# A change to a kernel

A Trainium2 kernel in Tile for eight cores. Each change is traced through the code before it is run; then its result is given, and at the end why.

## The inputs

From the reference program:

~~~python
D_MODEL = 2048
BATCH = 1
SEQ = 256
DEPTH = 2
CHUNK = 64
N_MIXERS = 2
N_LAYERS_A = (DEPTH + 1) // 2
N_LAYERS_B = DEPTH // 2
HEAD_DIM = 64
N_Q_HEADS = D_MODEL // HEAD_DIM
N_KV_HEADS = max(4, N_Q_HEADS // 8)
GQA_GROUP = N_Q_HEADS // N_KV_HEADS
WINDOW = 128
WIN_CHUNKS = WINDOW // CHUNK
QKV_WIDTH = (N_Q_HEADS + 2 * N_KV_HEADS) * HEAD_DIM
SGU_CHUNK = 128
SGU_WIDTH = D_MODEL
SGU_GROUPS = 16
SGU_GROUP_DIM = SGU_WIDTH // SGU_GROUPS
D_FF = -(-8 * D_MODEL // (3 * 256)) * 256
N_MOD = 6
EPS = 1e-6
NEG_INF = -1e30
kernel_name = "hybrid_swa_sink_gmlp_adaln_trunk"
_drawn_inputs = setup_float32
def setup_float32(seed: int = 0) -> dict:
    key = jax.random.key(0)
    ks = jax.random.split(key, 20)
    f32 = jnp.float32
    D = D_MODEL
    T = SGU_CHUNK
    nrm = lambda k, shape, s: jax.random.normal(k, shape, f32) * s
    return {
        "x": nrm(ks[0], (BATCH, SEQ, D), 1.0),
        "c": nrm(ks[1], (BATCH, D), 1.0),
        "w_ada": nrm(ks[2], (DEPTH, D, N_MOD * D), 0.5 * D ** -0.5),
        "b_ada": nrm(ks[3], (DEPTH, N_MOD * D), 0.02),
        "attn_w_qkv": nrm(ks[4], (N_LAYERS_A, D, QKV_WIDTH), D ** -0.5),
        "attn_q_gain": 1.0 + nrm(ks[5], (N_LAYERS_A, HEAD_DIM), 0.05),
        "attn_k_gain": 1.0 + nrm(ks[6], (N_LAYERS_A, HEAD_DIM), 0.05),
        "attn_sinks": nrm(ks[7], (N_LAYERS_A, N_Q_HEADS), 0.5),
        "attn_w_o": nrm(ks[8], (N_LAYERS_A, N_Q_HEADS * HEAD_DIM, D), (N_Q_HEADS * HEAD_DIM) ** -0.5),
        "sgu_w_in": nrm(ks[9], (N_LAYERS_B, D, 2 * SGU_WIDTH), D ** -0.5),
        "sgu_v_gain": 1.0 + nrm(ks[10], (N_LAYERS_B, SGU_WIDTH), 0.05),
        "sgu_w_s": nrm(ks[11], (N_LAYERS_B, SGU_GROUPS, T, T), T ** -0.5),
        "sgu_b_s": 1.0 + nrm(ks[12], (N_LAYERS_B, SGU_GROUPS, T), 0.05),
        "sgu_w_out": nrm(ks[13], (N_LAYERS_B, SGU_WIDTH, D), SGU_WIDTH ** -0.5),
        "ffn_w_gate": nrm(ks[14], (DEPTH, D, D_FF), D ** -0.5),
        "ffn_w_up": nrm(ks[15], (DEPTH, D, D_FF), D ** -0.5),
        "ffn_w_down": nrm(ks[16], (DEPTH, D_FF, D), D_FF ** -0.5),
    }
def setup_float32(seed=0):
    import zlib
    import numpy as np
    out = dict(_drawn_inputs(seed))
    spreads = {}
    factors = {'attn_q_gain': 8.0,
     'attn_k_gain': 8.0,
     'attn_sinks': 8.0,
     'sgu_v_gain': 6.197,
     'sgu_b_s': 5.385}
    for name, (base, spread) in spreads.items():
        noise = np.random.default_rng([zlib.crc32(name.encode()), seed]).standard_normal(out[name].shape)
        drawn = base * np.exp(spread * noise) if base else spread * noise
        out[name] = __import__('jax').numpy.asarray(drawn.astype(out[name].dtype))
    for name, factor in factors.items():
        out[name] = (out[name] * factor).astype(out[name].dtype)
    return out
def setup_inputs():
    return {k: jnp.asarray(v).astype(jnp.bfloat16) for k, v in setup_float32(0).items()}
~~~

## The kernel

This version passes the check below.

~~~python
import numpy as np
from concourse import mybir, bass
from concourse.masks import make_identity
R8 = ("core_a", "core_b", "hbm")
G = [list(range(8))]
BF = mybir.dt.bfloat16
F32 = mybir.dt.float32
AF = mybir.ActivationFunctionType
OP = mybir.AluOpType
AX = mybir.AxisListType
EPS = 1e-6
NEG = -1e30
def input_shard_spec():
    return {
        "x": (None, None, R8),
        "attn_sinks": (None, R8),
        "attn_w_o": (None, None, R8),
        "sgu_v_gain": (None, R8),
        "sgu_w_s": (None, R8, None, None),
        "sgu_b_s": (None, R8, None),
        "sgu_w_out": (None, None, R8),
        "ffn_w_gate": (None, None, R8),
        "ffn_w_up": (None, None, R8),
        "ffn_w_down": (None, R8, None),
    }
def _tables():
    p = np.arange(128)
    q = (p % 64)[:, None].astype(np.float64)
    c = np.arange(128)[None, :]
    d1 = np.abs(q + 64 - c)
    d2 = np.where(c < 64, np.abs(q - c), np.abs(q + 64 - (c - 64)))
    dist = np.concatenate([d1, d2], axis=1).astype(np.float32)
    cols = np.arange(16)[None, :]
    head = 4 * (cols // 2) + 2 * (cols % 2) + (p // 64)[:, None]
    slopes = (-(2.0 ** (-8.0 * (head + 1) / 32))).astype(np.float32)
    return dist, slopes
def kernel(tc, ins, outs):
    nc = tc.nc
    out = outs[0]
    x = ins["x"]
    dist_np, slopes_np = _tables()
    dist_d = nc.inline_tensor(dist_np, name="dist_tab")
    slope_d = nc.inline_tensor(slopes_np, name="slope_tab")
    pools = []
    def pool(*a, **k):
        cm = tc.tile_pool(*a, **k)
        p = cm.__enter__()
        pools.append(cm)
        return p
    cst = pool(name="cst", bufs=1)
    act = pool(name="act", bufs=1)
    wk = pool(name="wk", bufs=2)
    wts = pool(name="wts", bufs=1)
    ps = pool(name="ps", bufs=8, space=bass.MemoryType.PSUM)
    def bank(dtype=F32, name="bank"):
        n = 512 if dtype == F32 else 1024
        return ps.tile([128, n], dtype, tag="bank", name=name)
    ctx = tc.manual_schedule()
    ctx.__enter__()
    c_sb = cst.tile([16, 128], BF, name="c_sb")
    nc.scalar.dma_start(out=c_sb[:], in_=ins["c"][0, :].rearrange("(k p) -> k p", p=128))
    xo = cst.tile([128, 2, 256], BF, name="xo")
    nc.sync.dma_start(out=xo[:], in_=x[0, :, :].rearrange("(h p) f -> p h f", p=128))
    nc.scalar.preload_act_table_set("silu_and_others")
    wo = wts.tile([128, 16, 256], BF, tag="w8", bufs=6, name="wo")
    for q in range(2):
        nc.sync.dma_start(out=wo[:, 4 * q:4 * q + 4, :], in_=ins["attn_w_o"][0, 512 * q:512 * q + 512, :].rearrange("(k p) f -> p k f", p=128))
    pid = nc.sync.partition_id()
    last = []
    def wdma(o, i):
        d = nc.sync.dma_start(out=o, in_=i)
        last.append((d, 2 * int(np.prod(o.shape))))
        tot = 0
        for p, n in reversed(last):
            if tot >= 840000:
                tc.add_manual_dep(
                    d.ins, p.ins.name,
                    mybir.DependencyInfo(mybir.DependencyClass.Sync, mybir.DependencyReason.DATA),
                    reason="bounded load backlog",
                )
                break
            tot += n
        return d
    def w8(name):
        return wts.tile([128, 16, 256], BF, tag="w8", bufs=6, name=name)
    def load_part(t, c0, n, src, q, parts):
        kk = 16 // parts
        wdma(t[:, kk * q:kk * q + kk, c0:c0 + n], src[128 * kk * q:128 * kk * (q + 1), :].rearrange("(k p) f -> p k f", p=128))
    def load_half(t, c0, n, src, parts=4):
        for q in range(parts):
            load_part(t, c0, n, src, q, parts)
    wada = {}
    def load_ada(l, m):
        t = w8(f"ada{l}{m}")
        load_half(t, 0, 256, ins["w_ada"][l, :, bass.ds(pid * 256 + m * 2048, 256)])
        wada[l, m] = t
    load_ada(0, 1)
    ba_rows = cst.tile([24, 128], BF, name="ba_rows")
    for l in range(2):
        nc.sync.dma_start(
            out=ba_rows[12 * l:12 * l + 12, :],
            in_=ins["b_ada"][l, :].rearrange("(m r f) -> r m f", m=6, r=8)[bass.ds(pid, 1)].rearrange("o m (t p) -> (o m) t p", p=128),
        )
    slope = cst.tile([128, 2], F32, name="slope")
    nc.sync.dma_start(out=slope[:], in_=slope_d[:, bass.ds(pid * 2, 2)])
    load_ada(0, 0)
    wq = w8("wq")
    wkv = w8("wkv")
    wq_src = ins["attn_w_qkv"][0]
    load_half(wq, 0, 256, wq_src[:, bass.ds(pid * 256, 256)])
    kvh = pid // 2
    for cdst, base in ((0, 2048), (128, 2304)):
        load_half(wkv, cdst, 64, wq_src[:, bass.ds(kvh * 64 + base, 64)], 2)
    for q in (2, 3):
        load_part(wo, 0, 256, ins["attn_w_o"][0, :, :], q, 4)
    load_ada(0, 2)
    load_ada(0, 4)
    load_ada(0, 3)
    ident = cst.tile([128, 128], BF, name="ident")
    make_identity(nc, ident[:])
    ones = cst.tile([128, 128], BF, name="ones")
    nc.gpsimd.memset(ones[:], 1.0)
    mhalf = cst.tile([128, 1], F32, name="mhalf")
    nc.gpsimd.memset(mhalf[:], -0.5)
    half1 = cst.tile([128, 2], F32, name="half1")
    nc.gpsimd.memset(half1[:, 0:1], 0.5)
    nc.gpsimd.memset(half1[:, 1:2], 1.0)
    half5 = cst.tile([128, 1], F32, name="half5")
    nc.gpsimd.memset(half5[0:64, :], 0.5)
    nc.gpsimd.memset(half5[64:128, :], 1.0)
    epsb = cst.tile([128, 1], F32, name="epsb")
    nc.gpsimd.memset(epsb[:], EPS)
    wd = wts.tile([128, 6, 2048], BF, name="wd")
    nc.vector.memset(wd[0:64, 5, :], 0.0)
    ats = []
    for h in range(2):
        at = act.tile([128, 6, 128], BF, name=f"ffact{h}")
        nc.vector.memset(at[0:64, 5, :], 0.0)
        ats.append(at)
    identf = cst.tile([128, 128], F32, name="identf")
    nc.vector.tensor_copy(out=identf[:], in_=ident[:])
    blk = cst.tile([128, 128], BF, name="blk")
    nc.vector.memset(blk[:], 0.0)
    nc.vector.memset(blk[0:64, 0:64], 1.0 / 64)
    nc.vector.memset(blk[64:128, 64:128], 1.0 / 64)
    dist = cst.tile([128, 256], F32, name="dist")
    nc.gpsimd.dma_start(out=dist[:], in_=dist_d[:, :])
    sink_b = cst.tile([128, 2], BF, name="sink_b")
    gains_b = cst.tile([128, 2], BF, name="gains_b")
    for hh in range(2):
        nc.scalar.dma_start(
            out=sink_b[64 * hh:64 * hh + 64, :],
            in_=ins["attn_sinks"][0:1, :].rearrange("o (t hh) -> o hh t", hh=2)[:, hh, :].to_broadcast([64, 2]),
        )
        nc.gpsimd.dma_start(out=gains_b[64 * hh:64 * hh + 64, 0:1], in_=ins["attn_q_gain"][0, :].rearrange("(d o) -> d o", o=1))
        nc.gpsimd.dma_start(out=gains_b[64 * hh:64 * hh + 64, 1:2], in_=ins["attn_k_gain"][0, :].rearrange("(d o) -> d o", o=1))
    ffw = {}
    def load_a(l):
        a = wts.tile([128, 16, 768], BF, tag="fa", bufs=2, name=f"fa{l}")
        b = wts.tile([128, 16, 640], BF, tag="fb", bufs=1, name=f"fb{l}")
        for q in range(8):
            load_part(a, 0, 448, ins["ffn_w_gate"][l, :, 0:448], q, 8)
            load_part(b, 0, 384, ins["ffn_w_up"][l, :, 0:384], q, 8)
        ffw[l] = (a, b)
    def load_b(l):
        a, b = ffw[l]
        n = 8 if l else 4
        for q in range(n):
            load_part(a, 448, 320, ins["ffn_w_up"][l, :, 384:704], q, n)
            load_part(b, 384, 256, ins["ffn_w_gate"][l, :, 448:704], q, n)
    def load_d(l):
        d_s = ins["ffn_w_down"][l]
        n = 1024
        for c in range(0, 2048, n):
            for k, lo in enumerate((0, 128, 256, 448, 576)):
                wdma(wd[:, k, c:c + n], d_s[lo:lo + 128, c:c + n])
            wdma(wd[64:128, 5, c:c + n], d_s[384:448, c:c + n])
    load_a(0)
    load_b(0)
    load_d(0)
    load_ada(0, 5)
    load_ada(1, 1)
    load_ada(1, 0)
    wsg = {}
    for part, base in ((1, 2048), (0, 0)):
        wsg[part] = w8(f"wsg{part}")
        load_half(wsg[part], 0, 256, ins["sgu_w_in"][0, :, bass.ds(pid * 256 + base, 256)])
    load_ada(1, 2)
    wout = w8("wout")
    load_half(wout, 0, 256, ins["sgu_w_out"][0, :, :])
    load_ada(1, 4)
    load_ada(1, 3)
    load_a(1)
    load_b(1)
    gat = [act.tile([128, 8, 260], BF, name=f"gat{i}") for i in range(4)]
    stat = [act.tile([128, 9], F32, name=f"stat{i}") for i in range(4)]
    for t in stat:
        nc.gpsimd.memset(t[:, 8:9], 2048 * EPS)
    col = tc.collective(replica_groups=G, shared_outs=[t[:] for t in gat + stat], sems=32)
    cc = col.__enter__()
    sems = list(cc.sems)
    turn = {}
    def slot(kind, h):
        i = turn.get((kind, h), 0)
        turn[kind, h] = i + 1
        return (gat if kind == "g" else stat)[2 * h + i % 2]
    def take(kind, h):
        return slot(kind, h), sems.pop(0)
    def bcast(dst, src, sem, tile_, **kw):
        inc = cc.remote_dma_broadcast_einops(dst, src, remote_sem=sem, **kw)
        cc.wait_inc(sem, inc, acquire=[dst])
    def gather(h, mine, n=256):
        g, sem = take("g", h)
        bcast(g[:, :, 0:n], mine, sem, g, repeat="R p f -> S p R f")
        return g
    c_act = cst.tile([16, 128], BF, name="c_act")
    nc.scalar.activation(out=c_act[:], in_=c_sb[:], func=AF.Silu)
    nc.scalar.preload_act_table_set("natural_log_exp_and_others")
    cT = cst.tile([128, 16], BF, name="cT")
    baT = cst.tile([128, 24], F32, name="baT")
    resT = act.tile([128, 2, 2, 128], F32, name="resT")
    mod = {}
    def ada(l, m):
        w = wada[l, m]
        acc = bank(name="ada_ps")
        for t in range(2):
            for k in range(16):
                nc.tensor.matmul(acc[:, t:t + 1], lhsT=w[:, k, 128 * t:128 * t + 128], rhs=cT[:, k:k + 1], start=(k == 0), stop=(k == 15))
        o = cst.tile([128, 2], F32, name=f"mod{l}{m}")[:]
        i = 2 * (6 * l + m)
        if m in (1, 4):
            nc.vector.scalar_tensor_tensor(out=o, in0=acc[:, 0:2], scalar=1.0, in1=baT[:, i:i + 2], op0=OP.add, op1=OP.add)
        else:
            nc.vector.tensor_tensor(out=o, in0=acc[:, 0:2], in1=baT[:, i:i + 2], op=OP.add)
        mod[l, m] = o
    wsrc = cst.tile([128, 512], BF, name="wsrc")
    nc.vector.memset(wsrc[:], 0.0)
    def warm(n):
        b = bank(name="warm_ps")
        for _ in range(n):
            nc.tensor.matmul(b[:, 0:512], lhsT=wsrc[:, 0:128], rhs=wsrc[:], start=True, stop=True)
    xg = [None, None]
    sts = [None, None]
    mine_x = [[act.tile([128, 2, 130], BF, name=f"xs{h}{i}") for i in range(2)] for h in range(2)]
    for h in range(2):
        for i in range(2):
            nc.gpsimd.memset(mine_x[h][i][:, :, 128:130], 0.0)
    sqs = [None, None]
    def sq_stat(h):
        sqs[h] = wk.tile([128, 2, 128], BF, name="sqx", tag="sqx")
        nc.vector.tensor_tensor(out=sqs[h][:], in0=resT[:, h, :, :], in1=resT[:, h, :, :], op=OP.mult)
    def send_stat(h):
        sq = sqs[h]
        sp = bank(name="ssx_ps")
        for t in range(2):
            nc.tensor.matmul(sp[:, 0:1], lhsT=sq[:, t, :], rhs=ones[:, 0:1], start=(t == 0), stop=(t == 1))
        s0 = wk.tile([128, 1], F32, name="s0", bufs=4)
        nc.vector.tensor_copy(out=s0[:], in_=sp[:, 0:1])
        sa, sem = take("s", h)
        bcast(sa[:, 0:8].unsqueeze(2), s0[:], sem, sa, repeat="R p f -> S p R f")
        sts[h] = sa
    nth = [0, 0]
    def send_x(h, l, m_sh, m_sc):
        mine = mine_x[h][nth[h] % 2]
        nth[h] += 1
        if m_sh is not None:
            nc.gpsimd.tensor_copy(out=mine[:, :, 128], in_=mod[l, m_sh])
        for t in range(2):
            nc.scalar.activation(out=mine[:, t, 0:128], in_=resT[:, h, t, :], func=AF.Identity, scale=mod[l, m_sc][:, t:t + 1], bias=0.0)
        xg[h] = gather(h, mine[:].rearrange("p t r -> p (t r)"), 260)
    ROOT = 2048.0 ** 0.5
    rst = [None, None]
    rsb = [None, None]
    def stat_in(h):
        sa = sts[h]
        rs = wk.tile([128, 1], F32, name="rsx", bufs=4)
        nc.vector.reduce_sum(out=rs[:], in_=sa[:], axis=AX.X)
        nc.gpsimd.tensor_tensor(out=rs[:], in0=rs[:], in1=mhalf[:], op=OP.pow)
        rst[h] = rs
    def stat_bc(h):
        rs = rst[h]
        tp = bank(name="rs_ps")
        nc.tensor.matmul(tp[:, 0:128], lhsT=rs[:].to_broadcast([128, 128]), rhs=identf[:], start=True, stop=True)
        r = wk.tile([128, 128], F32, name="rsb", bufs=4)
        nc.scalar.activation(out=r[:], in_=tp[:, 0:128], func=AF.Copy, scale=ROOT)
        rsb[h] = r
    def recv_stat(h):
        stat_in(h)
        stat_bc(h)
    def xk(g, k, n):
        return g[:, k // 2, 130 * (k % 2):130 * (k % 2) + n]
    gk = cst.tile([128, 1], F32, name="gk")
    kb = act.tile([128, 256], BF, name="kb")
    kmid = act.tile([128, 128], BF, name="kmid")
    vb = act.tile([128, 2, 64], BF, name="vb")
    vmid = act.tile([128, 64], BF, name="vmid")
    sb2 = act.tile([128, 2, 4, 132], F32, tag="big", bufs=2, name="sb2")
    bias2 = act.tile([128, 2, 4, 132], F32, tag="big", bufs=2, name="bias2")
    sbt = [sb2[:, h] for h in range(2)]
    bias = [bias2[:, h, :, 0:128] for h in range(2)]
    qn = [None, None]
    shq = cst.tile([128, 4], F32, name="shq")
    shv = cst.tile([128, 64], F32, name="shv")
    qacc = [None, None]
    vacc = [None, None]
    def attn_consts():
        nc.vector.scalar_tensor_tensor(out=gk[:], in0=gains_b[:, 0:1], scalar=0.125, in1=gains_b[:, 1:2], op0=OP.mult, op1=OP.mult)
        for h in range(2):
            for t in range(2):
                for nl in range(2):
                    i = 2 * t + nl
                    d0 = 128 if nl == 0 else 0
                    nc.gpsimd.tensor_scalar(out=bias[h][:, i, :], in0=dist[:, d0:d0 + 128], scalar1=slope[:, t:t + 1], scalar2=None, op0=OP.mult)
                    nc.gpsimd.tensor_scalar(out=sbt[h][:, i, 128:129], in0=sink_b[:, t:t + 1], scalar1=-1.0, scalar2=None, op0=OP.mult)
        for t in range(2):
            nc.gpsimd.memset(bias[0][:, 2 * t, 64:128], NEG)
        for k in (0, 8):
            nc.vector.tensor_copy(out=wkv[:, k:k + 8, 64:128], in_=wkv[:, k:k + 8, 0:64])
    def qkv_mm(h, j):
        g = xg[h]
        n = 129 if h == 0 else 128
        if j == 0:
            qacc[h] = bank(name="qkv_ps")
        if j < 3:
            w = wq[:, :, 128 * j:128 * j + 128] if j < 2 else wkv[:, :, 0:128]
            for k in range(16):
                nc.tensor.matmul(qacc[h][:, 160 * j:160 * j + n], lhsT=w[:, k, :], rhs=xk(g, k, n), start=(k == 0), stop=(k == 15))
            if h == 0 and j == 2:
                nc.vector.tensor_copy(out=shq[:, 0:3], in_=qkv3(0)[:, :, 128])
                nc.vector.tensor_tensor(out=shq[:, 3:4], in0=shq[:, 2:3], in1=gk[:], op=OP.mult)
            return
        vacc[h] = bank(name="v_ps")
        for k in range(16):
            nc.tensor.matmul(vacc[h][:, 0:64], lhsT=xk(g, k, 128), rhs=wkv[:, k, 128:192], start=(k == 0), stop=(k == 15))
    def qkv3(h):
        return qacc[h][:, 0:480].rearrange("p (j c) -> p j c", j=3)
    def v_shift():
        acc = bank(name="sh_ps")
        for k in range(16):
            nc.tensor.matmul(acc[:, 0:64], lhsT=xk(xg[0], k, 129)[:, 128:129].to_broadcast([128, 128]), rhs=wkv[:, k, 128:192], start=(k == 0), stop=(k == 15))
        nc.vector.tensor_copy(out=shv[:], in_=acc[:, 0:64])
    sqt = [None, None]
    def qk_sq(h):
        tq = wk.tile([128, 3, 128], F32, name="tq")
        nc.vector.tensor_tensor(out=tq[:], in0=qkv3(h)[:, :, 0:128], in1=rsb[h][:].unsqueeze(1).to_broadcast([128, 3, 128]), op=OP.mult)
        sq = wk.tile([128, 3, 128], BF, name="sq")
        for j in range(3):
            nc.scalar.activation(out=sq[:, j, :], in_=tq[:, j, :], func=AF.Square, bias=shq[:, j:j + 1])
        kg = wk.tile([128, 128], F32, name="kg")
        nc.vector.tensor_scalar(out=kg[:], in0=tq[:, 2, :], scalar1=gk[:], scalar2=shq[:, 3:4], op0=OP.mult, op1=OP.add)
        sqt[h] = (tq, sq, kg)
    def qk_norm(h):
        tq, sq, kg = sqt[h]
        r = slice(128 * h, 128 * h + 128)
        sp = bank(name="sqs_ps")
        nc.tensor.matmul(sp[:, 0:384], lhsT=blk[:], rhs=sq[:].rearrange("p j r -> p (j r)"), start=True, stop=True)
        rr = wk.tile([128, 3, 128], F32, name="rr", bufs=1)
        rf = rr[:].rearrange("p j r -> p (j r)")
        nc.scalar.activation(out=rf, in_=sp[:, 0:384], func=AF.Ln, bias=epsb[:])
        nc.scalar.activation(out=rf, in_=rf, func=AF.Exp, scale=-0.5)
        q = wk.tile([128, 2, 128], BF, name="qn")
        nc.vector.tensor_tensor(out=kb[:, r], in0=kg[:], in1=rr[:, 2, :], op=OP.mult)
        for j in range(2):
            nc.vector.scalar_tensor_tensor(out=q[:, j, :], in0=tq[:, j, :], scalar=shq[:, j:j + 1], in1=rr[:, j, :], op0=OP.add, op1=OP.mult)
        qn[h] = q
        if h == 0:
            nc.gpsimd.tensor_copy(out=kmid[:, 64:128], in_=kb[:, 64:128])
        else:
            nc.gpsimd.tensor_copy(out=kmid[:, 0:64], in_=kb[:, 128:192])
    def v_evac(h):
        rv = wk.tile([128, 1], F32, name="rv1")
        nc.vector.tensor_scalar(out=rv[:], in0=rst[h][:], scalar1=ROOT, scalar2=None, op0=OP.mult)
        nc.vector.scalar_tensor_tensor(out=vb[:, h, :], in0=vacc[h][:, 0:64], scalar=rv[:], in1=shv[:], op0=OP.mult, op1=OP.add)
        if h == 0:
            nc.gpsimd.tensor_copy(out=vmid[64:128, :], in_=vb[64:128, 0, :])
        else:
            nc.gpsimd.tensor_copy(out=vmid[0:64, :], in_=vb[0:64, 1, :])
    pns = [None, None]
    def attn_s(h):
        q = qn[h]
        sp = bank(name="s_ps")
        keys = {0: kb[:, 0:128], 1: kb[:, 0:128], 2: kmid[:, :], 3: kb[:, 128:256]}
        if h == 0:
            keys[0] = kb[:, 0:128]
        for t in range(2):
            for nl in range(2):
                i = 2 * t + nl
                for hh in range(2):
                    pr = slice(64 * hh, 64 * hh + 64)
                    nc.tensor.matmul(sp[pr, 128 * i:128 * i + 128], lhsT=q[pr, t, 64 * nl:64 * nl + 64], rhs=keys[2 * h + nl][pr, :], start=True, stop=True)
        sb = sbt[h]
        nm = wk.tile([128, 4], F32, name="nm")
        sm = wk.tile([128, 4], F32, name="sm")
        p = wk.tile([128, 4, 130], BF, name="p")
        s4 = sp[:].rearrange("p (i c) -> p i c", i=4)
        for i in range(4):
            nc.vector.tensor_tensor_reduce(out=sb[:, i, 0:128], in0=s4[:, i, :], in1=bias[h][:, i, :], scale=-1.0, scalar=sb[:, i, 128:129], op0=OP.add, op1=OP.min, accum_out=nm[:, i:i + 1])
            nc.scalar.activation(out=p[:, i, 0:129], in_=sb[:, i, 0:129], func=AF.Exp, scale=-1.0, bias=nm[:, i:i + 1], accum_out=sm[:, i:i + 1])
        rc = wk.tile([128, 4], F32, name="rc")
        pn = wk.tile([128, 4, 128], BF, name="pn", tag="h1k", bufs=4)
        for t in range(2):
            ii = slice(2 * t, 2 * t + 2)
            nc.vector.reciprocal(out=rc[:, ii], in_=sm[:, ii])
            for i in (2 * t, 2 * t + 1):
                nc.vector.tensor_scalar(out=pn[:, i, :], in0=p[:, i, 0:128], scalar1=rc[:, i:i + 1], scalar2=None, op0=OP.mult)
        pns[h] = pn
    def attn_v(h):
        pn = pns[h]
        pt = bank(BF, "pt_ps")
        for i in range(4):
            nc.tensor.transpose(pt[:, 128 * i:128 * i + 128], pn[:, i, :], ident[:])
        pT = wk.tile([128, 4, 128], BF, name="pT", tag="h1k", bufs=4)
        nc.vector.tensor_copy(out=pT[:].rearrange("p i q -> p (i q)"), in_=pt[:, 0:512])
        oa = bank(name="o_ps")
        vals = {0: vb[:, 0, :], 1: vb[:, 0, :], 2: vmid[:, :], 3: vb[:, 1, :]}
        for t in range(2):
            for nl in range(2):
                i = 2 * t + nl
                for hh in range(2):
                    nc.tensor.matmul(oa[64 * hh:64 * hh + 64, 128 * t + 64 * nl:128 * t + 64 * nl + 64], lhsT=vals[2 * h + nl], rhs=pT[:, i, 64 * hh:64 * hh + 64], start=True, stop=True)
        om = wk.tile([128, 256], BF, name="om", tag="om")
        nc.scalar.copy(out=om[:], in_=oa[:, 0:256])
        return gather(h, om[:])
    def proj_res(h, w, g, gate):
        acc = bank(name="proj_ps")
        for t in range(2):
            for k in range(16):
                nc.tensor.matmul(acc[:, 128 * t:128 * t + 128], lhsT=w[:, k, 128 * t:128 * t + 128], rhs=g[:, k // 2, 128 * (k % 2):128 * (k % 2) + 128], start=(k == 0), stop=(k == 15))
        for t in range(2):
            nc.vector.scalar_tensor_tensor(out=resT[:, h, t, :], in0=acc[:, 128 * t:128 * t + 128], scalar=gate[:, t:t + 1], in1=resT[:, h, t, :], op0=OP.mult, op1=OP.add)
    shw = [cst.tile([128, 12], F32, name=f"shw{l}") for l in range(2)]
    guacc = {}
    def gu_src(l, j):
        a, b = ffw[l]
        if j < 3:
            return (a, 128 * j), (b, 128 * j)
        if j < 5:
            return (b, 384 + 128 * (j - 3)), (a, 512 + 128 * (j - 3))
        return ((a, 384),)
    def gu_mm(h, l, js, ks):
        n = 129 if h == 0 else 128
        for j in js:
            if (h, l, j) not in guacc:
                guacc[h, l, j] = bank(name="gu_ps")
            acc = guacc[h, l, j]
            for i, (w, o) in enumerate(gu_src(l, j)):
                for k in ks:
                    nc.tensor.matmul(acc[:, 256 * i:256 * i + n], lhsT=w[:, k, o:o + 128], rhs=xk(xg[h], k, n), start=(k == 0 and i == 0), stop=(k == 15 and (i == 1 or j == 5)))
    def gu_post(h, l, *js):
        gu_pre(h, l, *js)()
    def gu_pre(h, l, *js):
        at, sw, r = ats[h], shw[l], rsb[h]
        mid = []
        for j in js:
            acc = guacc.pop((h, l, j))
            if j < 5:
                v = acc[:].rearrange("p (i c) -> p i c", i=2)
                if h == 0:
                    nc.vector.tensor_tensor(out=sw[:, 2 * j:2 * j + 2], in0=v[:, :, 128], in1=half1[:], op=OP.mult)
                t1 = wk.tile([128, 2, 128], F32, name="t1", tag="t1", bufs=3)
                nc.vector.tensor_tensor(out=t1[:], in0=v[:, :, 0:128], in1=r[:].unsqueeze(1).to_broadcast([128, 2, 128]), op=OP.mult)
                mid.append((slice(0, 128), t1[:, 0, :], t1[:, 1, :], sw[:, 2 * j:2 * j + 1], sw[:, 2 * j + 1:2 * j + 2], t1[:, 0, :]))
            else:
                if h == 0:
                    nc.vector.tensor_tensor(out=sw[:, 10:11], in0=acc[:, 128:129], in1=half5[:], op=OP.mult)
                t1 = wk.tile([128, 2, 128], F32, name="t1b", tag="t1", bufs=3)
                nc.vector.tensor_tensor(out=t1[:, 0, :], in0=acc[:, 0:128], in1=r[:], op=OP.mult)
                mid.append((slice(64, 128), t1[0:64, 0, :], t1[64:128, 0, :], sw[0:64, 10:11], sw[64:128, 10:11], t1[64:128, 1, :]))
        ths = []
        for pr, g, u, shg, shu, zh in mid:
            th = wk.tile([128, 128], F32, name="th", tag="sil", bufs=4)
            nc.scalar.activation(out=th[pr, :], in_=g, func=AF.Tanh, scale=0.5, bias=shg)
            nc.scalar.activation(out=zh, in_=g, func=AF.Identity, scale=0.5, bias=shg)
            ths.append(th)
        def rest():
            for j, (pr, g, u, shg, shu, zh), th in zip(js, mid, ths):
                gu_end(at, j, pr, u, shu, zh, th)
        return rest
    def gu_end(at, j, pr, u, shu, zh, th):
            nc.vector.scalar_tensor_tensor(out=th[pr, :], in0=th[pr, :], scalar=1.0, in1=zh, op0=OP.add, op1=OP.mult)
            nc.vector.scalar_tensor_tensor(out=at[pr, j, :], in0=u, scalar=shu, in1=th[pr, :], op0=OP.add, op1=OP.mult)
    dps = [None, None]
    def down(h, q):
        if q == 0:
            dps[h] = act.tile([128, 16, 132], BF, tag="big", bufs=2, name="dp")
        for i in range(2 if q == 3 else 1):
            acc = bank(name="dn_ps")
            n = 2 if q == 3 else 4
            for j in range(n):
                f = 4 * q + n * i + j
                for k in range(6):
                    nc.tensor.matmul(acc[:, 128 * j:128 * j + 128], lhsT=wd[:, k, 128 * f:128 * f + 128], rhs=ats[h][:, k, :], start=(k == 0), stop=(k == 5))
            eng = nc.vector.tensor_copy if q + i in (1, 4) else nc.scalar.copy
            eng(out=dps[h][:, 4 * q + n * i:4 * q + n * i + n, 0:128], in_=acc[:, 0:128 * n].rearrange("p (j r) -> p j r", r=128))
        if q == 3:
            rv, sem = take("g", h)
            bcast(rv[:, :, 0:256].rearrange("p s (t r) -> p s t r", t=2), dps[h][:, :, 0:128].rearrange("p (s t) r -> p s t r", s=8), sem, rv, rearrange="R p S t f -> S p R t f")
            dps[h] = rv
    def recv_red(h, gate):
        acc = bank(name="red_ps")
        for t in range(2):
            for r in range(8):
                nc.tensor.matmul(acc[:, 128 * t:128 * t + 128], lhsT=ident[:], rhs=dps[h][:, r, 128 * t:128 * t + 128], start=(r == 0), stop=(r == 7))
        for t in range(2):
            nc.vector.scalar_tensor_tensor(out=resT[:, h, t, :], in0=acc[:, 128 * t:128 * t + 128], scalar=gate[:, t:t + 1], in1=resT[:, h, t, :], op0=OP.mult, op1=OP.add)
    vg_b = cst.tile([128, 2], BF, name="vg_b")
    bs_b = cst.tile([128, 2, 128], BF, name="bs_b")
    ws_sb = cst.tile([128, 2, 128], BF, name="ws_sb")
    wsT = cst.tile([128, 2, 128], BF, name="wsT")
    vg = cst.tile([128, 2], F32, name="vg")
    shz = cst.tile([128, 4], F32, name="shz")
    zz = [{}, {}]
    sgv = [None, None]
    svas = [None, None]
    def sgu_consts_load():
        nc.gpsimd.dma_start(out=vg_b[:], in_=ins["sgu_v_gain"][0, :].rearrange("(t p) -> p t", p=128))
        nc.gpsimd.dma_start(out=bs_b[:], in_=ins["sgu_b_s"][0:1, :, :].to_broadcast([128, 2, 128]))
        nc.gpsimd.dma_start(out=ws_sb[:], in_=ins["sgu_w_s"][0, :, :, :].rearrange("g t s -> t g s"))
    def sgu_consts():
        bk = bank(BF, "ws_ps")
        for g in range(2):
            nc.tensor.transpose(bk[:, 128 * g:128 * g + 128], ws_sb[:, g, :], ident[:])
        nc.vector.tensor_copy(out=wsT[:].rearrange("p g t -> p (g t)"), in_=bk[:, 0:256])
        nc.vector.memset(wsT[64:128, :, 0:64], 0.0)
        nc.vector.tensor_copy(out=vg[:], in_=vg_b[:])
    zacc = {}
    def sgu_zmm(h, part, hook=None):
        n = 129 if h == 0 else 128
        acc = bank(name="z_ps")
        for t in range(2):
            for k in range(16):
                nc.tensor.matmul(acc[:, 256 * t:256 * t + n], lhsT=wsg[part][:, k, 128 * t:128 * t + 128], rhs=xk(xg[h], k, n), start=(k == 0), stop=(k == 15))
                if hook is not None and t == 1 and k == 9:
                    hook()
        zacc[h, part] = acc
    def sgu_zpost(h, part):
        v = zacc[h, part][:].rearrange("p (i c) -> p i c", i=2)
        if h == 0:
            nc.vector.tensor_copy(out=shz[:, 2 * part:2 * part + 2], in_=v[:, :, 128])
        t1 = wk.tile([128, 2, 128], F32, name="zt", tag="t1", bufs=3)
        nc.vector.tensor_tensor(out=t1[:], in0=v[:, :, 0:128], in1=rsb[h][:].unsqueeze(1).to_broadcast([128, 2, 128]), op=OP.mult)
        z = wk.tile([128, 2, 128], BF, name=f"z{part}", tag="h1k", bufs=4)
        for t in range(2):
            GELU(z[:, t, :], t1[:, t, :], shz[:, 2 * part + t:2 * part + t + 1])
        zz[h][part] = z
    def GELU(o, i, b):
        nc.scalar.activation(out=o, in_=i, func=AF.Gelu, bias=b)
    def sgu_vsq(h):
        z = zz[h][1]
        sqs[h] = wk.tile([128, 2, 128], BF, name="sqv", tag="sqx")
        nc.vector.tensor_tensor(out=sqs[h][:], in0=z[:], in1=z[:], op=OP.mult)
    def sgu_v(h):
        z, sq = zz[h][1], sqs[h]
        sp = bank(name="ssv_ps")
        for t in range(2):
            nc.tensor.matmul(sp[:, 0:1], lhsT=sq[:, t, :], rhs=ones[:, 0:1], start=(t == 0), stop=(t == 1))
        s0 = wk.tile([128, 1], F32, name="sv0")
        nc.vector.tensor_copy(out=s0[:], in_=sp[:, 0:1])
        sva, sem = take("s", h)
        bcast(sva[:, 0:8].unsqueeze(2), s0[:], sem, sva, repeat="R p f -> S p R f")
        svas[h] = sva
    def sgu_vt(h):
        z = zz[h][1]
        vt = bank(BF, "vt_ps")
        for t in range(2):
            nc.vector.tensor_scalar(out=z[:, t, :], in0=z[:, t, :], scalar1=vg[:, t:t + 1], scalar2=None, op0=OP.mult)
        for t in range(2):
            nc.tensor.transpose(vt[:, 128 * t:128 * t + 128], z[:, t, :], ident[:])
        vT = wk.tile([128, 256], BF, name="vT")
        nc.vector.tensor_copy(out=vT[:], in_=vt[:, 0:256])
        sgv[h] = (svas[h], vT)
    svp = [None, None]
    def sgu_mix(h):
        sva, vT = sgv[h]
        rv = wk.tile([128, 1], F32, name="rv1")
        nc.vector.reduce_sum(out=rv[:], in_=sva[:], axis=AX.X)
        nc.gpsimd.tensor_tensor(out=rv[:], in0=rv[:], in1=mhalf[:], op=OP.pow)
        vs = wk.tile([128, 256], BF, name="vs", tag="vs")
        nc.vector.tensor_scalar(out=vs[:], in0=vT[:], scalar1=rv[:], scalar2=ROOT, op0=OP.mult, op1=OP.mult)
        sv = bank(name="sv_ps")
        for t in range(2):
            nc.tensor.matmul(sv[:, 128 * t:128 * t + 128], lhsT=vs[:, 128 * t:128 * t + 128], rhs=wsT[:, t, :], start=True, stop=True)
        svp[h] = sv
    def sgu_mix2(h):
        sv = svp[h]
        ym = wk.tile([128, 256], BF, name="ym", tag="om")
        yt = wk.tile([128, 256], F32, name="yt", tag="t1", bufs=3)
        nc.vector.tensor_tensor(out=yt[:], in0=sv[:, 0:256], in1=bs_b[:].rearrange("p t r -> p (t r)"), op=OP.add)
        nc.vector.tensor_tensor(out=ym[:], in0=yt[:], in1=zz[h][0][:].rearrange("p t r -> p (t r)"), op=OP.mult)
        return gather(h, ym[:])
    gB = wk.tile([128, 256], F32, name="gB", bufs=1)
    def to_rows(h):
        b = bank(name="rr_ps")
        for t in range(2):
            nc.tensor.transpose(b[:, 128 * t:128 * t + 128], resT[:, h, t, :], identf[:])
        nc.vector.tensor_copy(out=resT[:, h, :, :].rearrange("p t r -> p (t r)"), in_=b[:, 0:256])
    def gate_rows():
        b = bank(name="gb_ps")
        for t in range(2):
            nc.tensor.matmul(b[:, 128 * t:128 * t + 128], lhsT=mod[1, 5][:, t:t + 1].to_broadcast([128, 128]), rhs=identf[:], start=True, stop=True)
        nc.scalar.copy(out=gB[:], in_=b[:, 0:256])
    fin = [[None, None], [None, None]]
    dpr = [None, None]
    def dr_mm(h, u, acc, ks, r0=0, r1=8):
        for k in ks:
            nc.tensor.matmul(acc[:, 0:64 * (r1 - r0)].rearrange("p (r c) -> p r c", c=64), lhsT=ats[h][:, k, :], rhs=wd[:, k, :].rearrange("p (r c) -> p r c", r=8)[:, r0:r1, 64 * u:64 * u + 64], start=(k == 0), stop=(k == 5))
    def dr_new(h):
        dpr[h] = act.tile([128, 16, 132], BF, tag="big", bufs=2, name="dpr")
        fin[h] = [slot("g", h), None]
    def dr_out(h, u):
        return dpr[h][:].rearrange("p (s t) r -> p s t r", t=2)[:, :, u // 2, 64 * (u % 2):64 * (u % 2) + 64]
    def down_rows2(h):
        dr_new(h)
        accs = [bank(name="dr_ps") for _ in range(2)]
        for u in range(2):
            dr_mm(h, u, accs[u], range(5))
        for u in range(2):
            dr_mm(h, u, accs[u], (5,))
        nc.scalar.copy(out=dr_out(h, 0), in_=accs[0][:].rearrange("p (r c) -> p r c", r=8))
        nc.vector.tensor_copy(out=dr_out(h, 1), in_=accs[1][:].rearrange("p (r c) -> p r c", r=8))
        dr_send(h, 0)
    def down_rows(h, u, split=False):
        if u == 0:
            dr_new(h)
        o = dr_out(h, u)
        if split:
            for i, eng in ((0, nc.scalar.copy), (1, nc.vector.tensor_copy)):
                acc = bank(name="dr_ps")
                dr_mm(h, u, acc, range(6), 4 * i, 4 * i + 4)
                eng(out=o[:, 4 * i:4 * i + 4], in_=acc[:, 0:256].rearrange("p (r c) -> p r c", r=4))
        else:
            acc = bank(name="dr_ps")
            dr_mm(h, u, acc, range(6))
            (nc.vector.tensor_copy if u % 2 else nc.scalar.copy)(out=o, in_=acc[:].rearrange("p (r c) -> p r c", r=8))
        if u % 2:
            dr_send(h, u // 2)
    def dr_send(h, hf):
        g = fin[h][0]
        bcast(g[:, :, 128 * hf:128 * hf + 128], dpr[h][:].rearrange("p (s t) r -> p s t r", t=2)[:, :, hf, 0:128], sems.pop(0), g, rearrange="R p S f -> S p R f")
    def final(h, hf):
        g = fin[h][0]
        acc = bank(name="fr_ps")
        for r in range(8):
            nc.tensor.matmul(acc[:, 0:128], lhsT=ident[:], rhs=g[:, r, 128 * hf:128 * hf + 128], start=(r == 0), stop=(r == 7))
        ft = wk.tile([128, 128], F32, name="ft", tag="sil", bufs=4)
        nc.vector.tensor_tensor(out=ft[:], in0=acc[:, 0:128], in1=gB[:, 128 * hf:128 * hf + 128], op=OP.mult)
        fm = wk.tile([128, 128], BF, name="fm", tag="om")
        nc.vector.tensor_tensor(out=fm[:], in0=ft[:], in1=resT[:, h, hf, :], op=OP.add)
        if hf == 0:
            fin[h][1] = slot("g", h)
        fg = fin[h][1]
        bcast(fg[:, :, 128 * hf:128 * hf + 128], fm[:], sems.pop(0), fg, repeat="R p f -> S p R f")
        if hf == 1:
            nc.sync.dma_start(out=out[0, 128 * h:128 * h + 128, :].rearrange("r (c f) -> r c f", c=8), in_=fg[:, :, 0:256])
    b0 = bank(BF, "cT_ps")
    nc.tensor.transpose(b0[:, 0:16], c_act[:], ident[0:16, 0:16])
    nc.vector.tensor_copy(out=cT[:], in_=b0[:, 0:16])
    bk = bank(BF, "xo_ps")
    for h in range(2):
        for t in range(2):
            nc.tensor.transpose(bk[:, (2 * h + t) * 128:(2 * h + t) * 128 + 128], xo[:, h, 128 * t:128 * t + 128], ident[:])
    nc.vector.tensor_copy(out=resT[:].rearrange("p h t r -> p (h t r)"), in_=bk[:, 0:512])
    sq_stat(0)
    send_stat(0)
    sq_stat(1)
    send_stat(1)
    b1 = bank(BF, "ba_ps")
    nc.tensor.transpose(b1[:, 0:24], ba_rows[:], ident[0:24, 0:24])
    nc.vector.tensor_copy(out=baT[:], in_=b1[:, 0:24])
    ada(0, 1)
    warm(4)
    recv_stat(0)
    recv_stat(1)
    ada(0, 0)
    send_x(0, 0, 0, 1)
    send_x(1, 0, 0, 1)
    attn_consts()
    warm(8)
    qkv_mm(0, 0)
    qkv_mm(0, 1)
    qkv_mm(0, 2)
    qk_sq(0)
    qkv_mm(1, 0)
    qkv_mm(0, 3)
    qk_norm(0)
    v_shift()
    v_evac(0)
    qkv_mm(1, 1)
    attn_s(0)
    qkv_mm(1, 2)
    qkv_mm(1, 3)
    ada(0, 2)
    warm(3)
    og0 = attn_v(0)
    qk_sq(1)
    v_evac(1)
    ada(0, 4)
    warm(3)
    qk_norm(1)
    warm(4)
    proj_res(0, wo, og0, mod[0, 2])
    ada(0, 3)
    send_x(0, 0, 3, 4)
    attn_s(1)
    sq_stat(0)
    nc.scalar.preload_act_table_set("gelu_and_others")
    def gu_part(h, l, ph, q):
        gu_mm(h, l, (0, 1, 2) if ph == 0 else (3, 4, 5), range(4 * q, 4 * q + 4))
    def gu_posts(h, l, ph):
        gu_post(h, l, *((0, 1, 2) if ph == 0 else (3, 4, 5)))
    def gu(h, l, j):
        gu_mm(h, l, (j,), range(16))
        gu_post(h, l, j)
    def send(h, l, m_sh, m_sc):
        send_x(h, l, m_sh, m_sc)
        sq_stat(h)
    warm(6)
    gu_part(0, 0, 0, 0)
    ogs = [None, attn_v(1)]
    gu_part(0, 0, 0, 1)
    send_stat(0)
    gu_part(0, 0, 0, 2)
    stat_in(0)
    proj_res(1, wo, ogs[1], mod[0, 2])
    send(1, 0, 3, 4)
    gu_part(0, 0, 0, 3)
    stat_bc(0)
    gu_part(0, 0, 1, 0)
    send_stat(1)
    gu_posts(0, 0, 0)
    gu_part(1, 0, 0, 0)
    gu_part(0, 0, 1, 1)
    gu_part(1, 0, 0, 1)
    sgu_consts_load()
    stat_in(1)
    gu_part(0, 0, 1, 2)
    gu_part(0, 0, 1, 3)
    gu_posts(0, 0, 1)
    gu_part(1, 0, 0, 2)
    stat_bc(1)
    gu_part(1, 0, 0, 3)
    down(0, 0)
    down(0, 1)
    gu_posts(1, 0, 0)
    sgu_consts()
    gu_mm(1, 0, (3,), range(8))
    down(0, 2)
    down(0, 3)
    gu_mm(1, 0, (3,), range(8, 16))
    gu_post(1, 0, 3)
    ada(0, 5)
    gu_mm(1, 0, (4,), range(16))
    gu_post(1, 0, 4)
    recv_red(0, mod[0, 5])
    sq_stat(0)
    gu_mm(1, 0, (5,), range(16))
    ada(1, 1)
    send_stat(0)
    rest = gu_pre(1, 0, 5)
    ada(1, 0)
    send_x(0, 1, 0, 1)
    rest()
    stat_in(0)
    warm(2)
    down(1, 0)
    down(1, 1)
    sgu_zmm(0, 1, hook=lambda: stat_bc(0))
    sgu_zpost(0, 1)
    sgu_vsq(0)
    down(1, 2)
    sgu_v(0)
    sgu_vt(0)
    down(1, 3)
    load_d(1)
    load_ada(1, 5)
    sgu_zmm(0, 0)
    sgu_mix(0)
    sgu_zpost(0, 0)
    ogs[0] = sgu_mix2(0)
    ada(1, 2)
    warm(5)
    recv_red(1, mod[0, 5])
    send(1, 1, 0, 1)
    warm(2)
    send_stat(1)
    warm(4)
    ada(1, 4)
    proj_res(0, wout, ogs[0], mod[1, 2])
    sq_stat(0)
    stat_in(1)
    warm(2)
    def sts2():
        stat_bc(1)
        send_stat(0)
        ada(1, 3)
        send_x(0, 1, 3, 4)
    sgu_zmm(1, 1, hook=sts2)
    sgu_zpost(1, 1)
    sgu_vsq(1)
    sgu_zmm(1, 0, hook=lambda: sgu_v(1))
    sgu_vt(1)
    stat_in(0)
    warm(2)
    stat_bc(0)
    gu_part(0, 1, 0, 0)
    sgu_mix(1)
    sgu_zpost(1, 0)
    ogs[1] = sgu_mix2(1)
    gu_part(0, 1, 0, 1)
    gu_part(0, 1, 0, 2)
    proj_res(1, wout, ogs[1], mod[1, 2])
    send(1, 1, 3, 4)
    gu_part(0, 1, 0, 3)
    send_stat(1)
    gu_part(0, 1, 1, 0)
    gu_posts(0, 1, 0)
    stat_in(1)
    gu_part(1, 1, 0, 0)
    gu_part(1, 1, 0, 1)
    stat_bc(1)
    gu_part(1, 1, 0, 2)
    gu_part(1, 1, 0, 3)
    gu_posts(1, 1, 0)
    gu_part(0, 1, 1, 1)
    gu_part(0, 1, 1, 2)
    gu_part(0, 1, 1, 3)
    gu_posts(0, 1, 1)
    to_rows(0)
    to_rows(1)
    gu(1, 1, 3)
    down_rows(0, 0)
    down_rows(0, 1)
    ada(1, 5)
    down_rows(0, 2)
    gate_rows()
    down_rows(0, 3)
    final(0, 0)
    gu(1, 1, 4)
    gu(1, 1, 5)
    final(0, 1)
    down_rows2(1)
    down_rows(1, 2)
    down_rows(1, 3, True)
    final(1, 0)
    warm(2)
    final(1, 1)
    col.__exit__(None, None, None)
    ctx.__exit__(None, None, None)
    for cm in reversed(pools):
        cm.__exit__(None, None, None)
~~~

## The check

Each version is built for the chip and then run in the instruction-level simulator with its race detector on. The run must end, and the outputs must be finite and agree with the reference within bounds. A version can fail by a data race, a semaphore race, a deadlock, NaN or inf, wrong values, a read of memory that it has not written, or a refusal by the build. The simulator fills memory that was never written with NaN and refuses most reads of bytes that still belong to an earlier tile. Tile gives a tile its slot at its first write; tiles of one tag take their slots in the order in which the code first writes them, while other ready work may be reordered; a deadlock over slots is found when the kernel is built. The race detector takes semaphore waits and drains, with what follows from them, as order. Queue order serves between TensorE's matmuls and transposes, except in the row-tile case below; on another engine it does not order a compute instruction's write after an earlier compute instruction's read, whatever the distance. It also counts as data races, when nothing orders them, two engines on one PSUM bank and 32-partition quadrant, reads included; two matmuls from different row tiles of one tiling mode into one bank and quadrant; and two Pool instructions in which different Q7 cores both read or both write the same 16 partitions, the cores being counted from each operand's start partition. A wait on an engine's compute instruction covers its earlier compute instructions. Most reads of SBUF or PSUM bytes last written under another tensor's name are refused, padding included.

## Change 1, to the kernel above

~~~diff
--- before.py
+++ after.py
@@ -639,8 +639,12 @@
         bcast(g[:, :, 128 * hf:128 * hf + 128], dpr[h][:].rearrange("p (s t) r -> p s t r", t=2)[:, :, hf, 0:128], sems.pop(0), g, rearrange="R p S f -> S p R f")
     def final(h, hf):
         g = fin[h][0]
-        acc = bank(name="fr_ps")
-        for r in range(8):
+        if h == 0:
+            acc = wk.tile([128, 128], F32, name="fs", tag="sil", bufs=4)
+            nc.vector.tensor_reduce(out=acc[:], in_=g[:, :, 128 * hf:128 * hf + 128].rearrange("p r f -> p f r"), op=OP.add, axis=AX.X)
+        else:
+            acc = bank(name="fr_ps")
+        for r in range(8 if h else 0):
             nc.tensor.matmul(acc[:, 0:128], lhsT=ident[:], rhs=g[:, r, 128 * hf:128 * hf + 128], start=(r == 0), stop=(r == 7))
         ft = wk.tile([128, 128], F32, name="ft", tag="sil", bufs=4)
         nc.vector.tensor_tensor(out=ft[:], in0=acc[:, 0:128], in1=gB[:, 128 * hf:128 * hf + 128], op=OP.mult)
@@ -801,8 +805,8 @@
     sgu_vt(1)
     stat_in(0)
     warm(2)
+    gu_part(0, 1, 0, 0)
     stat_bc(0)
-    gu_part(0, 1, 0, 0)
     sgu_mix(1)
     sgu_zpost(1, 0)
     ogs[1] = sgu_mix2(1)
@@ -815,13 +819,13 @@
     gu_part(0, 1, 1, 0)
     gu_posts(0, 1, 0)
     stat_in(1)
+    gu_part(0, 1, 1, 1)
     gu_part(1, 1, 0, 0)
     gu_part(1, 1, 0, 1)
     stat_bc(1)
     gu_part(1, 1, 0, 2)
     gu_part(1, 1, 0, 3)
     gu_posts(1, 1, 0)
-    gu_part(0, 1, 1, 1)
     gu_part(0, 1, 1, 2)
     gu_part(0, 1, 1, 3)
     gu_posts(0, 1, 1)
~~~

### Trace

1. Hunk by hunk.
 - `final`, h == 0: `acc` becomes an SBUF tile `fs` [128, 128] F32 in tag `sil` (4 slots), filled by one VectorE `tensor_reduce` over `g[:, :, 128*hf:128*hf+128]` viewed as `p f r`. The eight `ident` matmuls and the `fr_ps` bank remain only for h == 1.
 - `gu_part(0, 1, 0, 0)` moves ahead of `stat_bc(0)`: three `gu_ps` banks, the `rs_ps` bank, and `rsb[0]`.
 - `gu_part(0, 1, 1, 1)` moves ahead of `gu_part(1, 1, 0, 0)`: banks of (0,1,3), (0,1,4), (0,1,5), k = 4..7.

2. Are the operands of the reduce legal and shaped right? `g` is `gat`, [128, 8, 260] BF. For hf = 0 the slice is [128, 8, 128]; permuted it is [128, 128, 8] with steps 1 and 260. `axis=AX.X` folds the innermost eight, giving [128, 128] to match `acc[:]`. For hf = 1 the columns are 128..255, inside 260. The input is bf16 in SBUF and the output F32, so no low-precision accumulation arises. The Trainium skill's VectorE page says compute is FP32 inside and reduction runs along the free dimension; this reduction does. Partition dim 0 is untouched. Same sum over r = 0..7 as the matmuls gave.

3. Is `g` landed when VectorE reads it? `dr_send(0, hf)` issues `bcast` with `cc.wait_inc(sem, inc, acquire=[dst])` on that half. The reader changes from TensorE to VectorE; `stat_in` already has VectorE `reduce_sum` reading a buffer acquired by the same call. In code order `down_rows(0, 1)` sends half 0 and `down_rows(0, 3)` half 1, both before `final(0, 0)`. Half 1 may arrive while half 0 is read: columns 128..255 against 0..127, disjoint in every r row. The acquire supplies the arrival edge.

4. Could a remote write hit `g` after the read, now that TensorE no longer reads it? `fin[0][1] = slot("g", 0)` takes the other buffer, and no later h = 0 slot call exists. The final broadcast goes to that other buffer, last read as `xg[0]` by `gu_mm`. A peer sends `fm` only after receiving this core's `dr_send`, whose copy waits on a `dr_mm` behind those matmuls in TensorE completion order. In that chain the reduce, behind the same `acquire=[dst]`, takes the place of the removed matmuls.

5. Slots of `sil`: `final(0, 0)` takes `fs`, `ft`; then `gu(1,1,4)` and `gu(1,1,5)` take one `th` each; `final(0, 1)` takes `fs`, `ft`. `fs` is last read by the multiply into `ft`, and `ft` by the add into `fm`. Each `th` ends in `gu_end`. At most two of these are live in code order before their readers, so no cycle over four slots. `fs` is 512 bytes, as `th` is, so the tag does not grow. The VectorE write then read of `fs` is a tracked dependency.

6. Is there a cross-core stall from VectorE waiting in `final(0, 0)`? Every core's half-0 and half-1 sends precede its own reduce and need nothing after it. No cycle.

7. Hunk 2, banks. Live at the move: z(1,0), held until `sgu_zpost(1, 0)`. Then `gu_ps` ×3, `rs_ps`, `sv_ps`: six of eight. Then z and `rs_ps` go, `sv_ps` goes at `sgu_mix2`, and proj and ssx come and go. At `gu_part(0, 1, 1, 0)` the count is 3 + 3 plus short ones. Likely slots follow releases, and six fits.

8. Does anything moved read `rsb[0]` early? `gu_mm` reads only `xg[0]` and weights; `rsb[0]` is read in `gu_pre`, at `gu_posts(0, 1, 0)`, after `stat_bc(0)`. `rst[0]` comes from `stat_in(0)`, still earlier. `xg[0]` was set by `send_x(0, 1, 3, 4)` in `sts2`, issued before on every core.

9. Hunk 3. Order of k for j = 3, 4, 5: 0..3, 4..7, then 8..11, 12..15; still contiguous, start only at k = 0, i = 0. The PSUM page of the Trainium skill says `first_mm` clears bits of its own bank only; `gu_part(1, 1, 0, 0)` opens three other banks, so the half-built sums survive. For i = 1, k = 0 lacks start and overwrites cleared bits, in the first part, unmoved. No new allocation: 3 + 3 + `rs_ps` = 7 at `stat_bc(1)`.

10. Weighing: no fault surfaced. The riskiest new access is VectorE's reduce of the remotely written `g`; the `acquire=[dst]` in `bcast` closes it, and the permuted fp32-output reduce keeps the values. A pass is the forecast.

Verdict before the run: it passes the check (chance of passing: 90 in 100).

### Result

The version passed the check.

## Why change 1 passed

A near version was refused by the build:

~~~text
ValueError: Not enough space for pool "wts" with 140 kb per partition, max_allocated=0 in MemoryType.SB. There was 139.46875 kb per partition left
Pool allocated at kernel.py:56
~~~

From that version to this one:

~~~diff
--- before.py
+++ after.py
@@ -641,5 +641,5 @@
         g = fin[h][0]
         if h == 0:
-            acc = wk.tile([128, 128], F32, name="fs", tag="fs", bufs=2)
+            acc = wk.tile([128, 128], F32, name="fs", tag="sil", bufs=4)
             nc.vector.tensor_reduce(out=acc[:], in_=g[:, :, 128 * hf:128 * hf + 128].rearrange("p r f -> p f r"), op=OP.add, axis=AX.X)
         else:
~~~

The version holds, and the place where it could most easily have broken is SBUF space. Counted from the code, `wts` holds `w8` 6 × 8 KiB, `fa` 2 × 24 KiB, `fb` 20 KiB and `wd` 24 KiB, which is 140 KiB. That is the "140 kb" of the message.

The near version wrote `tag="fs", bufs=2`. This added two slots of 128 × 4 = 512 bytes in `wk`, opened before `wts`, and left 139.46875 KiB, 544 bytes short. Without those 1,024 bytes 140.46875 KiB remain, a margin of 480 bytes. The line `name="fs", tag="sil", bufs=4` lets the new tile share slots already sized at 512 bytes for `th` and `ft`, so nothing grows. That tiles of one tag share its slots is Tile's rule. The limit comes from the message.

The shared slots do not lock. `fs` is read by the multiply into `ft`, `ft` by the add into `fm`, and `th` in `gu_end`. At most two of four are held around `final`.

The reduce itself is ordered by `acquire=[dst]` in `bcast`. The wait is only declared, and this core's later reads of that buffer wait for the count, whichever engine reads. Its output is F32 and both halves of `g` are sent earlier.

On a chip. No chip run of this version is shown, and a pass in the simulator leaves that open.

The trace in hindsight. The forecast was right. Step 5 decided the space question with "`fs` is 512 bytes, as `th` is, so the tag does not grow", though it did not total the pools, and so did not show that only 480 bytes were spare. Step 3 closed the arrival of the remote data. Recounted: the reduce's steps of 1 and 260, six banks at `sgu_mix(1)`, and seven at `stat_bc(1)` all stand. In step 7, "slots follow releases" is not shown by the trace; the build's success settles that this order has no deadlock over slots. The pass also settles the slot order of `sil` and the split accumulation groups of step 9.

To carry over. When a change adds an SBUF tile to a kernel whose pools nearly fill memory, check whether its tag is new or shared, whether its size exceeds that tag's slot, and whether a slot of a shared tag is free when the new tile needs it or can come free, the last reader of the earlier tile in it not waiting on the new tile.
